# A change to a kernel

A Trainium2 kernel in Tile. Each change is traced through the code before it is run; then its result is given, and at the end why.

## The inputs

From the reference program:

~~~python
D_MODEL = 1024
BATCH = 1
SEQ = 2048
DEPTH = 1
GDN_HEADS = 8
GDN_HEAD_DIM = 128
GDN_WIDTH = GDN_HEADS * GDN_HEAD_DIM
GDN_CONV = 4
CHUNK = 64
CONV_WIDTH = 1024
SHORT_CONV = 3
MIX_WIDTH = GDN_WIDTH + CONV_WIDTH
EPS = 1e-6
PROJ_SPLITS = (
    3 * GDN_WIDTH,
    GDN_WIDTH,
    GDN_HEADS,
    GDN_HEADS,
    CONV_WIDTH,
    CONV_WIDTH,
    CONV_WIDTH,
    CONV_WIDTH,
)
PROJ_WIDTH = sum(PROJ_SPLITS)
kernel_name = "hybrid_gdn_shortconv_block"
_drawn_inputs = setup_inputs
def setup_inputs(seed: int = 0) -> dict:
    key = jax.random.key(seed)
    ks = jax.random.split(key, 12)
    f32 = jnp.float32
    x = jax.random.normal(ks[0], (BATCH, SEQ, D_MODEL), f32)
    norm_in_w = 1.0 + 0.02 * jax.random.normal(ks[1], (DEPTH, D_MODEL), f32)
    w_in = jax.random.normal(ks[2], (DEPTH, D_MODEL, PROJ_WIDTH), f32) * D_MODEL ** -0.5
    conv_qkv_w = jax.random.normal(ks[3], (DEPTH, GDN_CONV, 3 * GDN_WIDTH), f32) * GDN_CONV ** -0.5
    A_log = jnp.log(jax.random.uniform(ks[4], (DEPTH, GDN_HEADS), f32, minval=1.0, maxval=16.0))
    dt = jnp.exp(jax.random.uniform(ks[5], (DEPTH, GDN_HEADS), f32,
                                    minval=math.log(1e-3), maxval=math.log(1e-1)))
    dt_bias = dt + jnp.log(-jnp.expm1(-dt))
    gdn_norm_w = 1.0 + 0.02 * jax.random.normal(ks[6], (DEPTH, GDN_HEAD_DIM), f32)
    conv_w = jax.random.normal(ks[7], (DEPTH, SHORT_CONV, CONV_WIDTH), f32) * SHORT_CONV ** -0.5
    conv_b = 0.01 * jax.random.normal(ks[8], (DEPTH, CONV_WIDTH), f32)
    w_out = jax.random.normal(ks[9], (DEPTH, MIX_WIDTH, D_MODEL), f32) * MIX_WIDTH ** -0.5
    final_norm_w = 1.0 + 0.02 * jax.random.normal(ks[10], (D_MODEL,), f32)
    return {"x": x, "norm_in_w": norm_in_w, "w_in": w_in, "conv_qkv_w": conv_qkv_w,
            "A_log": A_log, "dt_bias": dt_bias, "gdn_norm_w": gdn_norm_w,
            "conv_w": conv_w, "conv_b": conv_b, "w_out": w_out,
            "final_norm_w": final_norm_w}
def setup_inputs(seed=0):
    import zlib
    import numpy as np
    out = dict(_drawn_inputs(seed))
    spreads = {}
    factors = {'norm_in_w': 2.811, 'gdn_norm_w': 7.763, 'conv_b': 8.0, 'final_norm_w': 2.923}
    for name, (base, spread) in spreads.items():
        noise = np.random.default_rng([zlib.crc32(name.encode()), seed]).standard_normal(out[name].shape)
        drawn = base * np.exp(spread * noise) if base else spread * noise
        out[name] = jnp.asarray(drawn.astype(out[name].dtype))
    for name, factor in factors.items():
        out[name] = (out[name] * factor).astype(out[name].dtype)
    return out
~~~

## The kernel

This version passes the check below. Lines that stand in the diff are not repeated here, as marked.

~~~python
import math
from contextlib import ExitStack
import concourse.bass as bass
import concourse.tile as tile
from concourse import mybir
from concourse.masks import make_identity
from concourse._compat import with_exitstack
F32 = mybir.dt.float32
F32R = mybir.dt.float32r
AF = mybir.ActivationFunctionType
ALU = mybir.AluOpType
P = 128
EPS = 1e-6
PSUM = bass.MemoryType.PSUM
DRAM = bass.MemoryType.DRAM
@with_exitstack
def hybrid_layer_kernel(ctx, tc, x, norm_in_w, w_in, conv_qkv_w, A_log, dt_bias, gdn_norm_w,
                        conv_w, conv_b, w_out, final_norm_w, out):
    nc = tc.nc
    PE, ACT, DVE, POOL, SP = nc.tensor, nc.scalar, nc.vector, nc.gpsimd, nc.sync
    T, D = x.shape[-2], x.shape[-1]
    H = A_log.shape[-1]
    G = conv_b.shape[-1] // P
    KD = D // P
    HALF = T // 2
    BLK = min(512, HALF)
    NB = HALF // BLK
    NC = HALF // P
    CB = BLK // P
    KM = H + G
    NW = min(512, D)
    NN = D // NW
    R = H * NC
    xf = x[0]
    w_in, w_out = w_in[0], w_out[0]
    outf = out[0]
    w_in_v = w_in.rearrange("(k p) n -> p k n", p=P)
    w_out_v = w_out.rearrange("(k p) n -> p k n", p=P)
    colq, colk, colv, colz = 0, H * P, 2 * H * P, 3 * H * P
    colba = 4 * H * P
    colb = colba + 2 * H
    colc = colb + G * P
    colh = colc + G * P
    colzc = colh + G * P
    const = ctx.enter_context(tc.tile_pool(name="const", bufs=1))
    dram = ctx.enter_context(tc.tile_pool(name="dram", bufs=1, space=DRAM))
    psd = ctx.enter_context(tc.tile_pool(name="psd", bufs=3, space=PSUM))
    pst = ctx.enter_context(tc.tile_pool(name="pst", bufs=2, space=PSUM))
    psr = ctx.enter_context(tc.tile_pool(name="psr", bufs=2, space=PSUM))
    pso = ctx.enter_context(tc.tile_pool(name="pso", bufs=1, space=PSUM))
    def ps_dense():
        return psd.tile([P, 512], F32, tag="d", name="ps_d")
    def ps_t():
        return pst.tile([P, 512], F32, tag="t", name="ps_t")
    def ps_r():
        return psr.tile([P, 512], F32, tag="r", name="ps_r")
    mixd = dram.tile([T // P, P, KM, P], F32, name="mixd")
    ident = const.tile([P, P], F32, name="ident")
    make_identity(nc, ident)
    ones = const.tile([P, P], F32, name="ones")
    POOL.memset(ones, 1.0)
    incl = const.tile([P, P], F32, name="incl")
    POOL.affine_select(out=incl, in_=ones, pattern=[[1, P]], compare_op=ALU.is_ge, fill=0.0,
                       base=0, channel_multiplier=-1)
    after = const.tile([P, P], F32, name="after")
    POOL.affine_select(out=after, in_=ones, pattern=[[-1, P]], compare_op=ALU.is_ge, fill=0.0,
                       base=-1, channel_multiplier=1)
    mid = const.tile([P, P], F32, name="mid")
    POOL.affine_select(out=mid, in_=ones, pattern=[[0, P]], compare_op=ALU.is_ge, fill=0.0,
                       base=P // 2 - 1, channel_multiplier=-1)
    cent = const.tile([P, P], F32, name="cent")
    DVE.tensor_tensor(cent, incl, mid, op=ALU.subtract)
    ncent = const.tile([P, P], F32, name="ncent")
    DVE.tensor_tensor(ncent, mid, incl, op=ALU.subtract)
    half_pow = const.tile([P, max(NC, 8)], F32, name="half_pow")
    POOL.memset(half_pow, 0.5)
    nhalf_pow = const.tile([P, max(NC, 8)], F32, name="nhalf_pow")
    POOL.memset(nhalf_pow, -0.5)
    n1, n2, n3 = 4 * 3 * H, 3 * G, G
    rows_a = const.tile([P, P], F32, name="rows_a")
    rows_b = const.tile([P, P], F32, name="rows_b")
    POOL.memset(rows_a, 0.0)
    POOL.memset(rows_b, 0.0)
    SP.dma_start(rows_b[0:KD, :], norm_in_w[0].rearrange("(t c) -> t c", c=P))
    SP.dma_start(rows_b[KD:KD + 1, :], gdn_norm_w)
    SP.dma_start(rows_a[0:n1, :], conv_qkv_w[0].rearrange("j (t c) -> (j t) c", c=P))
    SP.dma_start(rows_a[n1:n1 + n2, :], conv_w[0].rearrange("j (t c) -> (j t) c", c=P))
    SP.dma_start(rows_a[n1 + n2:n1 + n2 + n3, :], conv_b[0].rearrange("(t c) -> t c", c=P))
    cols_a = const.tile([P, P], F32, name="cols_a")
    cols_b = const.tile([P, 16], F32, name="cols_b")
    pw = ps_t()
    PE.transpose(pw[:, 0:P], rows_a, ident)
    PE.transpose(pw[:, P:2 * P], rows_b, ident)
    DVE.tensor_copy(cols_a, pw[:, 0:P])
    DVE.tensor_copy(cols_b, pw[:, P:P + 16])
    def wq(j, t):
        i = j * 3 * H + t
        return cols_a[:, i:i + 1]
    def wc(j, t):
        i = n1 + j * G + t
        return cols_a[:, i:i + 1]
    def bc(t):
        i = n1 + n2 + t
        return cols_a[:, i:i + 1]
    gnw = cols_b[:, KD:KD + 1]
    nexpA = const.tile([P, H], F32, name="nexpA")
    dtb = const.tile([P, H], F32, name="dtb")
    SP.dma_start(nexpA, A_log.to_broadcast([P, H]))
    SP.dma_start(dtb, dt_bias.to_broadcast([P, H]))
    ACT.activation(nexpA, nexpA, AF.Exp)
    DVE.tensor_scalar(nexpA, nexpA, -1.0, None, op0=ALU.mult)
    S_all = const.tile([P, H, P], F32, name="S_all")
    Wt = [const.tile([P, NC, P], F32, name=f"Wt{i}") for i in range(2)]
    for w in Wt:
        POOL.memset(w, 0.0)
    Vt = const.tile([P, NC, 64], F32, name="Vt")
    POOL.memset(Vt, 0.0)
    halo = const.tile([P, 3 * H, 3], F32, name="halo")
    POOL.memset(halo, 0.0)
    halo_c = const.tile([P, G, 2], F32, name="halo_c")
    POOL.memset(halo_c, 0.0)
    with ExitStack() as main:
# ... lines 123 to 214 stand in the diff
            DVE.tensor_tensor(s, e, ab, op=ALU.mult)
            z = small("z2")
# ... lines 217 to 293 stand in the diff
            for b in range(NB):
                sl = slice(b * CB, (b + 1) * CB)
                pk = ps_t()
                for i in range(CB):
                    PE.transpose(pk[:, i * P:(i + 1) * P], kq[:, b * CB + i, 0, :], ident)
                for i in range(CB):
# ... lines 300 to 313 stand in the diff
                    c = c0 + i
                    PE.matmul(pq[:, i * 256:(i + 1) * 256], kq[:, c, 0, :],
                              kq[:, c].rearrange("p a i -> p (a i)"), start=True, stop=True)
                for i in range(2):
                    c = c0 + i
                    DVE.scalar_tensor_tensor(
# ... lines 320 to 325 stand in the diff
                SP.dma_start(nd[a].rearrange("c r x -> r c x"), NA[r0:r0 + 32, :, 0, r0:r0 + 32])
# ... lines 327 to 346 stand in the diff
                for i in range(CB):
                    c = b * CB + i
# ... lines 349 to 354 stand in the diff
                for i in range(CB):
# ... lines 356 to 377 stand in the diff
                              W[p1:p1 + 32, c, p1:p1 + 32], start=True, stop=True)
                    if a == 0:
                        PE.matmul(pq[p1:p1 + 32, c * 32:(c + 1) * 32], W[p1:p1 + 32, c, p1:p1 + 32],
                                  Q[p1:p1 + 32, c, 0:32], start=True, stop=True)
                DVE.tensor_copy(W[p0:p0 + 32, :, p1:p1 + 32],
                                pq[p0:p0 + 32, 0:N1].rearrange("p (c i) -> p c i", i=32))
# ... lines 384 to 406 stand in the diff
                    c = b * CB + i
                    first = half == 0 and c == 0
                    r = sm.tile([P, P], F32, tag="r", name="r")
                    if first:
                        DVE.tensor_scalar(r, vp[:, c, :], -1.0, None, op0=ALU.mult)
                    else:
                        pa = ps_r()
# ... lines 414 to 493 stand in the diff
        fnw = wo.tile([P, D], F32, name="fnw")
        SP.dma_start(fnw, final_norm_w.rearrange("(a d) -> a d", a=1).to_broadcast([P, D]))
        wh, wl = [], []
        for k in range(KM):
            raw = mp.tile([P, D], F32, tag="wor", name="wor")
            SP.dma_start(raw, w_out_v[:, k, :])
            a = wo.tile([P, D], F32R, name=f"woh{k}")
            b = wo.tile([P, D], F32R, name=f"wol{k}")
            ACT.activation(a, raw, AF.Copy)
            DVE.tensor_tensor(b, raw, a, op=ALU.subtract)
            wh.append(a)
            wl.append(b)
        for t in range(T // P):
            mr = mp.tile([P, KM, P], F32, tag="mr", name="mr", bufs=1)
            SP.dma_start(mr, mixd[t])
            mh = mp.tile([P, KM, P], F32R, tag="mh", name="mh")
            ml = mp.tile([P, KM, P], F32R, tag="ml", name="ml")
            ACT.activation(mh, mr, AF.Copy)
            DVE.tensor_tensor(ml, mr, mh, op=ALU.subtract)
            xx = mp.tile([P, D], F32, tag="xo", name="xo")
            SP.dma_start(xx, xf[t * P:(t + 1) * P, :])
            for n in range(NN):
                ns = slice(n * NW, (n + 1) * NW)
                ps = ps_dense()[:, 0:NW]
                for k in range(KM):
                    PE.matmul(ps, mh[:, k, :], wh[k][:, ns], start=k == 0, stop=False)
                    PE.matmul(ps, mh[:, k, :], wl[k][:, ns], start=False, stop=False)
                    PE.matmul(ps, ml[:, k, :], wh[k][:, ns], start=False, stop=k == KM - 1)
                DVE.tensor_tensor(xx[:, ns], ps, xx[:, ns], op=ALU.add)
            ss = mp.tile([P, 1], F32, tag="fs", name="fs")
            junk = mp.tile([P, D], F32, tag="wor", name="junkf")
            ACT.activation(junk, xx, AF.Square, accum_out=ss)
            DVE.tensor_scalar(ss, ss, 1.0 / D, EPS, op0=ALU.mult, op1=ALU.add)
            rs = mp.tile([P, 1], F32, tag="fr", name="fr")
            POOL.tensor_tensor(rs, ss, nhalf_pow[:, 0:1], op=ALU.pow)
            DVE.scalar_tensor_tensor(xx, xx, rs, fnw, op0=ALU.mult, op1=ALU.mult)
            SP.dma_start(outf[t * P:(t + 1) * P, :], xx)
_INS = ["x", "norm_in_w", "w_in", "conv_qkv_w", "A_log", "dt_bias", "gdn_norm_w", "conv_w", "conv_b",
        "w_out", "final_norm_w"]
def kernel(**inputs):
    import numpy as _np
    import concourse.bacc as _bacc
    import concourse.tile as _tile
    from concourse import mybir as _mybir
    from concourse.bass_utils import run_bass_kernel_spmd as _run
    nc = _bacc.Bacc("TRN2", target_bir_lowering=False, num_devices=1)
    arrays, args = {}, []
    for name in _INS:
        a = _np.ascontiguousarray(inputs[name])
        arrays[f"in_{name}_dram"] = a
        args.append(nc.dram_tensor(f"in_{name}_dram", a.shape, _mybir.dt.from_np(a.dtype),
                                   kind="ExternalInput").ap())
    shape = inputs["x"].shape
    args.append(nc.dram_tensor("out_0_dram", shape, _mybir.dt.from_np(_np.dtype("float32")),
                               kind="ExternalOutput").ap())
    with _tile.TileContext(nc) as tc:
        hybrid_layer_kernel(tc, *args)
    r = _run(nc, [arrays], core_ids=[0])
    return r.results[0]["out_0_dram"]
~~~

## The check

Each version is built for the chip and then run in the instruction-level simulator with its race detector on. The run must end, and the outputs must be finite and agree with the reference within bounds. A version can fail by a data race, a semaphore race, a deadlock, NaN or inf, wrong values, a read of memory that it has not written, or a refusal by the build. The simulator fills memory that was never written with NaN and refuses most reads of bytes that still belong to an earlier tile. Tile gives a tile its slot at its first write; tiles of one tag take their slots in the order in which the code first writes them, while other ready work may be reordered; a deadlock over slots is found when the kernel is built.

## Change 1, to the kernel above

~~~diff
--- before.py
+++ after.py
@@ -123,92 +123,144 @@
         hp = main.enter_context(tc.tile_pool(name="hp", bufs=1))
         wst = main.enter_context(tc.tile_pool(name="wst", bufs=2))
         sm = main.enter_context(tc.tile_pool(name="sm", bufs=2))
-        tp = main.enter_context(tc.tile_pool(name="tp", bufs=5))
+        tp = main.enter_context(tc.tile_pool(name="tp", bufs=6))
         hd = main.enter_context(tc.tile_pool(name="hd", bufs=1))
+        tasks = []
+        clock = [0]
+        done = set()
+        def spawn(gen, wait=0):
+            tasks.append([clock[0] + wait, gen])
+        def slot():
+            clock[0] += 1
+            for t in list(tasks):
+                if t[0] <= clock[0]:
+                    try:
+                        t[0] = clock[0] + next(t[1])
+                    except StopIteration:
+                        tasks.remove(t)
+        def need(*keys):
+            while not all(k in done for k in keys):
+                yield 1
         def t4(name):
             return tp.tile([P, HALF + 3], F32, tag="t4", name=name)
-        def prep_h(half):
-            xh, xl = {}, {}
-            for b in range(NB):
-                xt = []
+        def norm_x(half, b, out):
+            for i in range(CB):
+                t0 = half * HALF + b * BLK + i * P
+                xx = t4("xx")[:, 0:D]
+                SP.dma_start(xx, xf[t0:t0 + P, :])
+                out.append(xx)
+            yield 2
+            for xx in out:
+                ss = sm.tile([P, 1], F32, tag="ss", name="ss", bufs=4)
+                junk = psd.tile([P, 512], F32, tag="d", name="junk")
+                s2 = sm.tile([P, 2], F32, tag="s2", name="s2", bufs=4)
+                nj = (D + 511) // 512
+                for j in range(nj):
+                    w = min(512, D - j * 512)
+                    ACT.activation(junk[:, 0:w], xx[:, j * 512:j * 512 + w], AF.Square,
+                                   accum_out=s2[:, j:j + 1])
+                if nj == 2:
+                    DVE.tensor_tensor(ss, s2[:, 0:1], s2[:, 1:2], op=ALU.add)
+                    DVE.tensor_scalar(ss, ss, 1.0 / D, EPS, op0=ALU.mult, op1=ALU.add)
+                else:
+                    DVE.tensor_scalar(ss, s2[:, 0:1], 1.0 / D, EPS, op0=ALU.mult, op1=ALU.add)
+                rs = sm.tile([P, 1], F32, tag="rs", name="rs", bufs=4)
+                POOL.tensor_tensor(rs, ss, nhalf_pow[:, 0:1], op=ALU.pow)
+                yield 1
+                DVE.tensor_scalar(xx, xx, rs, None, op0=ALU.mult)
+        def trans_x(b, xt, xs):
+            xh, xl = xs
+            for k in range(KD):
+                pt = ps_t()
                 for i in range(CB):
-                    t0 = half * HALF + b * BLK + i * P
-                    xx = t4("xx")[:, 0:D] if D <= HALF + 3 else tp.tile([P, D], F32, tag="xbig", name="xx")
-                    SP.dma_start(xx, xf[t0:t0 + P, :])
-                    ss = sm.tile([P, 1], F32, tag="ss", name="ss", bufs=4)
-                    junk = wst.tile([P, D], F32, tag="junk", name="junk", bufs=1)
-                    ACT.activation(junk, xx, AF.Square, accum_out=ss)
-                    DVE.tensor_scalar(ss, ss, 1.0 / D, EPS, op0=ALU.mult, op1=ALU.add)
-                    rs = sm.tile([P, 1], F32, tag="rs", name="rs", bufs=4)
-                    POOL.tensor_tensor(rs, ss, nhalf_pow[:, 0:1], op=ALU.pow)
-                    DVE.tensor_scalar(xx, xx, rs, None, op0=ALU.mult)
-                    xt.append(xx)
-                for k in range(KD):
-                    pt = ps_t()
-                    for i in range(CB):
-                        PE.transpose(pt[:, i * P:(i + 1) * P], xt[i][:, k * P:(k + 1) * P], ident)
-                    hh = hp.tile([P, BLK], F32R, tag=f"xh{k}_{b}", name="hh")
-                    hl = hp.tile([P, BLK], F32R, tag=f"xl{k}_{b}", name="hl")
-                    ACT.activation(hh, pt[:, 0:BLK], AF.Copy, scale=cols_b[:, k:k + 1])
-                    DVE.scalar_tensor_tensor(hl, pt[:, 0:BLK], cols_b[:, k:k + 1], hh,
-                                             op0=ALU.mult, op1=ALU.subtract)
-                    xh[k, b], xl[k, b] = hh, hl
-            return xh, xl
-        def load_w(col):
-            raw = wst.tile([P, KD, P], F32, tag="wr", name="raw")
-            SP.dma_start(raw, w_in_v[:, :, col:col + P])
-            wh = wst.tile([P, KD, P], F32R, tag="wh", name="wh")
-            wl = wst.tile([P, KD, P], F32R, tag="wl", name="wl")
-            ACT.activation(wh, raw, AF.Copy)
-            DVE.tensor_tensor(wl, raw, wh, op=ALU.subtract)
-            return wh, wl
+                    PE.transpose(pt[:, i * P:(i + 1) * P], xt[i][:, k * P:(k + 1) * P], ident)
+                hh = hp.tile([P, BLK], F32R, tag=f"xh{k}_{b}", name="hh")
+                hl = hp.tile([P, BLK], F32R, tag=f"xl{k}_{b}", name="hl")
+                ACT.activation(hh, pt[:, 0:BLK], AF.Copy, scale=cols_b[:, k:k + 1])
+                DVE.scalar_tensor_tensor(hl, pt[:, 0:BLK], cols_b[:, k:k + 1], hh,
+                                         op0=ALU.mult, op1=ALU.subtract)
+                xh[k, b], xl[k, b] = hh, hl
+        def run(gen):
+            for _ in gen:
+                pass
+        raws, splits = {}, {}
+        def fetch(i):
+            if i < len(cols):
+                col, ba = cols[i]
+                raw = wst.tile([P, KD, P], F32, tag="wr", name="raw")
+                if ba:
+                    SP.dma_start(raw[:, :, 0:2 * H], w_in_v[:, :, colba:colba + 2 * H])
+                    POOL.memset(raw[:, :, 2 * H:P], 0.0)
+                else:
+                    SP.dma_start(raw, w_in_v[:, :, col:col + P])
+                raws[i] = raw
+        def split(i):
+            if i < len(cols):
+                raw, ba = raws.pop(i), cols[i][1]
+                wh = wst.tile([P, KD, P], F32R, tag="wh", name="wh")
+                ACT.activation(wh, raw, AF.Copy)
+                yield 1
+                if ba:
+                    DVE.tensor_tensor(wh[:, :, 2 * H:4 * H], raw[:, :, 0:2 * H], wh[:, :, 0:2 * H],
+                                      op=ALU.subtract)
+                    wl = None
+                else:
+                    wl = wst.tile([P, KD, P], F32R, tag="wl", name="wl")
+                    DVE.tensor_tensor(wl, raw, wh, op=ALU.subtract)
+                splits[i] = (wh, wl)
+        cur = [0]
+        def next_w():
+            i = cur[0]
+            cur[0] += 1
+            while i not in splits:
+                slot()
+            w = splits.pop(i)
+            fetch(i + 2)
+            spawn(split(i + 1), 1)
+            return w
         def dense(w, b, xs):
             xh, xl = xs
             wh, wl = w
             ps = ps_dense()
+            mm = []
             for k in range(KD):
-                PE.matmul(ps[:, 0:BLK], wh[:, k, :], xh[k, b], start=k == 0, stop=False)
-                PE.matmul(ps[:, 0:BLK], wh[:, k, :], xl[k, b], start=False, stop=False)
-                PE.matmul(ps[:, 0:BLK], wl[:, k, :], xh[k, b], start=False, stop=k == KD - 1)
+                mm += [(wh, k, xh), (wh, k, xl)] + ([(wl, k, xh)] if wl is not None else [])
+            for n, (w_, k, x_) in enumerate(mm):
+                PE.matmul(ps[:, 0:BLK], w_[:, k, :], x_[k, b], start=n == 0, stop=n == len(mm) - 1)
+                if n % 8 == 7 and n + 1 < len(mm):
+                    slot()
             return ps[:, 0:BLK]
         def gates(half, xs):
-            xh, xl = xs
-            raw = wst.tile([P, KD, P], F32, tag="wr", name="raw")
-            SP.dma_start(raw[:, :, 0:2 * H], w_in_v[:, :, colba:colba + 2 * H])
-            POOL.memset(raw[:, :, 2 * H:P], 0.0)
-            wab = wst.tile([P, KD, P], F32R, tag="wh", name="wab")
-            ACT.activation(wab, raw, AF.Copy)
-            DVE.tensor_tensor(wab[:, :, 2 * H:4 * H], raw[:, :, 0:2 * H], wab[:, :, 0:2 * H],
-                              op=ALU.subtract)
+            w = next_w()
             rows = t4("rows")
             for b in range(NB):
-                ps = ps_dense()
-                for k in range(KD):
-                    PE.matmul(ps[:, 0:BLK], wab[:, k, :], xh[k, b], start=k == 0, stop=False)
-                    PE.matmul(ps[:, 0:BLK], wab[:, k, :], xl[k, b], start=False, stop=k == KD - 1)
-                ACT.activation(rows[0:4 * H, b * BLK:(b + 1) * BLK], ps[0:4 * H, 0:BLK], AF.Copy)
+                ps = dense(w, b, xs)
+                ACT.activation(rows[0:4 * H, b * BLK:(b + 1) * BLK], ps[0:4 * H, :], AF.Copy)
+                slot()
+            spawn(gates_post(half, rows), 1)
+        def gates_post(half, rows):
             pt = ps_t()
             for c in range(NC):
                 PE.transpose(pt[:, c * 4 * H:(c + 1) * 4 * H], rows[0:4 * H, c * P:(c + 1) * P],
                              ident[0:4 * H, 0:4 * H])
             ptv = pt[:, 0:NC * 4 * H].rearrange("p (c j) -> p c j", j=4 * H)
-            lo = sm.tile([P, NC, 2 * H], F32, tag="lo", name="lo")
+            lo = sm.tile([P, NC, 2 * H], F32, tag="lo", name="lo", bufs=1)
             DVE.tensor_copy(lo, ptv[:, :, 2 * H:4 * H])
-            def small(name):
-                return sm.tile([P, H, NC], F32, tag=name, name=name)
-            tmp = sm.tile([P, 2 * H, NC], F32, tag="batmp", name="batmp")
+            def small(name, bufs=1):
+                return sm.tile([P, H, NC], F32, tag=name, name=name, bufs=bufs)
+            tmp = sm.tile([P, 2 * H, NC], F32, tag="batmp", name="batmp", bufs=1)
             DVE.tensor_tensor(tmp.rearrange("p h c -> p c h"), ptv[:, :, 0:2 * H], lo, op=ALU.add)
-            beta = small("beta")
-            ACT.activation(beta, tmp[:, 0:H, :], AF.Exp, scale=-1.0)
-            DVE.tensor_scalar(beta, beta, 1.0, None, op0=ALU.add)
-            DVE.reciprocal(beta, beta)
+            yield 1
             y = small("y")
             DVE.tensor_tensor(y, tmp[:, H:2 * H, :], dtb.unsqueeze(2).to_broadcast([P, H, NC]),
                               op=ALU.add)
             ab = small("ab")
             DVE.scalar_tensor_tensor(ab, y, -1.0, y, op0=ALU.mult, op1=ALU.max)
+            beta = small("beta", 2)
+            ACT.activation(beta, tmp[:, 0:H, :], AF.Exp, scale=-1.0)
             e = small("e")
             ACT.activation(e, ab, AF.Exp, scale=-1.0)
+            yield 1
             DVE.tensor_scalar(ab, e, 2.0, None, op0=ALU.add)
             DVE.reciprocal(ab, ab)
             s = small("s")
@@ -217,77 +269,112 @@
             DVE.tensor_tensor(z, s, s, op=ALU.mult)
             p = small("poly")
             DVE.tensor_scalar(p, z, 1.0 / 15, 1.0 / 13, op0=ALU.mult, op1=ALU.add)
+            yield 1
             for d in (11, 9, 7, 5, 3, 1):
                 DVE.tensor_tensor(p, p, z, op=ALU.mult)
                 DVE.tensor_scalar(p, p, 1.0 / d, None, op0=ALU.add)
+            yield 1
             DVE.scalar_tensor_tensor(p, s, 2.0, p, op0=ALU.mult, op1=ALU.mult)
             DVE.scalar_tensor_tensor(p, y, 0.0, p, op0=ALU.max, op1=ALU.add)
             g = small("g")
             DVE.tensor_tensor(g, p, nexpA.unsqueeze(2).to_broadcast([P, H, NC]), op=ALU.mult)
+            DVE.tensor_scalar(beta, beta, 1.0, None, op0=ALU.add)
+            DVE.reciprocal(beta, beta)
+            yield 2
             gv = g.rearrange("p h c -> p (h c)")
             pg = ps_t()
             for i, m in enumerate((incl, after, ones, ncent)):
                 PE.matmul(pg[:, i * R:(i + 1) * R], m, gv, start=True, stop=True)
-            dec = sm.tile([P, 3, H, NC], F32, tag="dec", name="dec")
-            ACT.activation(dec.rearrange("p a h c -> p (a h c)"), pg[:, 0:3 * R], AF.Exp)
-            ngc = small("ngc")
-            DVE.tensor_copy(ngc.rearrange("p h c -> p (h c)"), pg[:, 3 * R:4 * R])
             pr = ps_t()
             PE.matmul(pr[0:R, 0:P], gv, cent, start=True, stop=True)
             PE.matmul(pr[0:R, P:2 * P], gv, incl, start=True, stop=True)
-            grow = sm.tile([R, 2, P], F32, tag="grow", name="grow")
+            yield 1
+            dec = sm.tile([P, 3, H, NC], F32, tag="dec", name="dec")
+            ACT.activation(dec.rearrange("p a h c -> p (a h c)"), pg[:, 0:3 * R], AF.Exp)
+            ngc = small("ngc", 2)
+            DVE.tensor_copy(ngc.rearrange("p h c -> p (h c)"), pg[:, 3 * R:4 * R])
+            grow = sm.tile([R, 2, P], F32, tag="grow", name="grow", bufs=1)
             DVE.tensor_copy(grow[:, 0, :], pr[0:R, 0:P])
             ACT.activation(grow[:, 1, :], pr[0:R, P:2 * P], AF.Exp)
+            yield 1
             gd = dram.tile([2, H, NC, P], F32, tag=f"gd{half}", name="gd")
             SP.dma_start(gd.rearrange("a h c i -> (h c) a i"), grow)
-            return beta, dec, ngc, gd
-        def conv_head(half, h, xs, which, kq, vT):
-            col, t = {"k": (colk, H + h), "q": (colq, h), "v": (colv, 2 * H + h)}[which]
-            col = col + h * P
-            w = load_w(col)
-            raw = t4("craw")
-            POOL.tensor_copy(raw[:, 0:3], halo[:, t, :])
-            for b in range(NB):
-                ps = dense(w, b, xs)
-                ACT.activation(raw[:, 3 + b * BLK:3 + (b + 1) * BLK], ps, AF.Copy)
+            gts[half] = (beta, dec, ngc, gd)
+            done.add(("g", half))
+        gts = {}
+        def conv_post(half, h, t, raw, which, st):
             if half == 0:
-                POOL.tensor_copy(halo[:, t, :], raw[:, HALF:HALF + 3])
+                DVE.tensor_copy(halo[:, t, :], raw[:, HALF:HALF + 3])
             acc = t4("cacc")[:, 0:HALF]
             DVE.tensor_scalar(acc, raw[:, 3:3 + HALF], wq(3, t), None, op0=ALU.mult)
+            yield 1
             for j in (2, 1, 0):
                 DVE.scalar_tensor_tensor(acc, raw[:, j:j + HALF], wq(j, t), acc,
                                          op0=ALU.mult, op1=ALU.add)
-            accv = acc.rearrange("p (c i) -> p c i", i=P)
+                yield 1
             if which == "v":
-                ACT.activation(vT, acc, AF.Silu)
+                ACT.activation(acc, acc, AF.Silu)
+                st["v"] = acc
             else:
-                ACT.activation(kq[:, :, 0 if which == "k" else 1, :], accv, AF.Silu)
-        def dense_head(half, h, xs):
-            kq = hd.tile([P, NC, 2, P], F32, tag="kq", name="kq", bufs=2)
-            vT = hd.tile([P, HALF], F32, tag="vT", name="vT")
+                ACT.activation(st["kq"][:, :, 0 if which == "k" else 1, :],
+                               acc.rearrange("p (c i) -> p c i", i=P), AF.Silu)
+            done.add((which, half, h))
+        def conv_head(half, h, xs, which, st):
+            t = {"k": H + h, "q": h, "v": 2 * H + h}[which]
+            w = next_w()
+            raw = t4("craw")
+            if half == 0:
+                DVE.memset(raw[:, 0:3], 0.0)
+            else:
+                DVE.tensor_copy(raw[:, 0:3], halo[:, t, :])
+            for b in range(NB):
+                ps = dense(w, b, xs)
+                ACT.activation(raw[:, 3 + b * BLK:3 + (b + 1) * BLK], ps, AF.Copy)
+                slot()
+            spawn(conv_post(half, h, t, raw, which, st), 0)
+        def wait_for(*keys):
+            while not all(k in done for k in keys):
+                slot()
+        def head(half, h, xs):
+            idx = half * H + h
+            if idx >= 2:
+                wait_for(("rec", idx - 2))
+            st = {"kq": hd.tile([P, NC, 2, P], F32, tag="kq", name="kq", bufs=2)}
+            for which in ("k", "q", "v"):
+                conv_head(half, h, xs, which, st)
+                if which == "k":
+                    spawn(gdn(half, h, st), 1)
+            return st
+        def zhead(half, h, xs, st):
+            idx = half * H + h
+            if idx:
+                wait_for(*[("on", idx - 1, b) for b in range(NB)], ("mix", idx - 1))
             zs = hd.tile([P, HALF], F32, tag="zs", name="zs")
-            for which in ("k", "q", "v"):
-                conv_head(half, h, xs, which, kq, vT)
-            w = load_w(colz + h * P)
+            w = next_w()
             for b in range(NB):
                 ps = dense(w, b, xs)
                 ACT.activation(zs[:, b * BLK:(b + 1) * BLK], ps, AF.Silu)
-            return kq, vT, zs
-        def gdn_pre(half, h, gt, kq, vT):
-            beta, dec, ngc, gd = gt
+                slot()
+            st["z"] = zs
+            done.add(("z", half, h))
+        def gdn(half, h, st):
+            idx = half * H + h
+            yield from need(("g", half))
+            if idx:
+                yield from need(("na", idx - 1))
+            kq = st["kq"]
+            beta, dec, ngc, gd = gts[half]
             E = hd.tile([P, NC, P], F32, tag="E", name="E")
             SP.dma_start(E, gd[0, h:h + 1].to_broadcast([P, NC, P]))
-            qs = hd.tile([P, NC, P], F32, tag="qs", name="qs")
-            SP.dma_start(qs, gd[1, h:h + 1].to_broadcast([P, NC, P]))
+            yield 2
             POOL.affine_select(out=E, in_=E, pattern=[[0, NC], [1, P]], compare_op=ALU.is_ge,
                                fill=-1e30, base=0, channel_multiplier=-1)
-            for c in range(NC):
-                ACT.activation(E[:, c, :], E[:, c, :], AF.Exp, bias=ngc[:, h, c:c + 1])
+            yield from need(("k", half, h))
+            yield 1
             kss = sm.tile([P, NC], F32, tag="kss", name="kss")
             qss = sm.tile([P, NC], F32, tag="qss", name="qss")
             junk = sm.tile([P, P], F32, tag="junk2", name="junk2", bufs=1)
-            kst = hd.tile([P, NC, P], F32, tag="kst", name="kst")
-            vp = hd.tile([P, NC, P], F32, tag="vp", name="vp", bufs=2)
+            kst = hd.tile([P, NC, P], F32, tag="kst", name="kst", bufs=2)
             cj = sm.tile([P, NC], F32, tag="cj", name="cj")
             ce = sm.tile([P, NC], F32, tag="ce", name="ce")
             rn = sm.tile([P, NC], F32, tag="rn", name="rn")
@@ -300,14 +387,20 @@
                     c = b * CB + i
                     ACT.activation(junk, pk[:, i * P:(i + 1) * P], AF.Square,
                                    accum_out=kss[:, c:c + 1])
+                yield 1
                 DVE.tensor_scalar(rn[:, sl], kss[:, sl], EPS, None, op0=ALU.add)
                 DVE.reciprocal(cj[:, sl], rn[:, sl])
                 DVE.tensor_tensor(cj[:, sl], cj[:, sl], beta[:, h, sl], op=ALU.mult)
                 DVE.tensor_tensor(ce[:, sl], cj[:, sl], dec[:, 1, h, sl], op=ALU.mult)
                 DVE.tensor_tensor(kst[:, sl, :], pk[:, 0:BLK].rearrange("p (c i) -> p c i", i=P),
                                   ce[:, sl].unsqueeze(2).to_broadcast([P, CB, P]), op=ALU.mult)
-                POOL.tensor_tensor(rn[:, sl], rn[:, sl], half_pow[:, 0:CB], op=ALU.pow)
-            NA = hd.tile([P, NC, 2, P], F32, tag="NA", name="NA")
+                yield 1
+            for c in range(NC):
+                ACT.activation(E[:, c, :], E[:, c, :], AF.Exp, bias=ngc[:, h, c:c + 1])
+            POOL.tensor_tensor(rn, rn, half_pow[:, 0:NC], op=ALU.pow)
+            yield from need(("q", half, h))
+            yield 1
+            NA = hd.tile([P, NC, 2, P], F32, tag="NA", name="NA", bufs=2)
             for c0 in range(0, NC, 2):
                 pq = ps_t()
                 for i in range(2):
@@ -320,6 +413,10 @@
                         NA[:, c], pq[:, i * 256:(i + 1) * 256].rearrange("p (a i) -> p a i", a=2),
                         cj[:, c:c + 1], E[:, c, :].unsqueeze(1).to_broadcast([P, 2, P]),
                         op0=ALU.mult, op1=ALU.mult)
+                yield 1
+            done.add(("na", idx))
+            if idx:
+                yield from need(("w", idx - 1))
             nd = dram.tile([4, NC, 32, 32], F32, tag="nd", name="nd", bufs=2)
             for a in range(4):
                 r0 = a * 32
@@ -327,20 +424,16 @@
             npart = 4 * NC
             nb = hd.tile([npart, 32, 32], F32, tag="nb", name="nb")
             SP.dma_start(nb.rearrange("p r x -> p (r x)"), nd.rearrange("a c r x -> (a c) (r x)"))
-            tmp = hd.tile([npart, 16 * 16], F32, tag="nbt", name="nbt")
-            for m in range(30, 0, -1):
-                n = 31 - m
-                tv = tmp[:, 0:m * n].rearrange("p (r x) -> p r x", x=n)
-                POOL.tensor_tensor(tv, nb[:, 0:m, m:m + 1].to_broadcast([npart, m, n]),
-                                   nb[:, m:m + 1, m + 1:32].to_broadcast([npart, m, n]), op=ALU.mult)
-                POOL.tensor_tensor(nb[:, 0:m, m + 1:32], nb[:, 0:m, m + 1:32], tv, op=ALU.subtract)
-            POOL.memset(nb.rearrange("p r x -> p (r x)")[:, 0:1024:33], -1.0)
-            wd = dram.tile([4, NC, 32, 32], F32, tag="wd", name="wd", bufs=2)
-            SP.dma_start(wd.rearrange("a c r x -> (a c) (r x)"), nb.rearrange("p r x -> p (r x)"))
-            W = Wt[h % 2]
-            for a in range(4):
-                r0 = a * 32
-                SP.dma_start(W[r0:r0 + 32, :, r0:r0 + 32], wd[a].rearrange("c r x -> r c x"))
+            W = Wt[idx % 2]
+            spawn(invert(nb, W, ("w", idx)), 3)
+            if idx:
+                yield from need(("rec", idx - 1))
+            qs = hd.tile([P, NC, P], F32, tag="qs", name="qs")
+            SP.dma_start(qs, gd[1, h:h + 1].to_broadcast([P, NC, P]))
+            yield from need(("v", half, h))
+            yield 1
+            vp = hd.tile([P, NC, P], F32, tag="vp", name="vp")
+            vT = st["v"]
             for b in range(NB):
                 sl = slice(b * CB, (b + 1) * CB)
                 pv = ps_t()
@@ -349,6 +442,7 @@
                     PE.transpose(pv[:, i * P:(i + 1) * P], vT[:, c * P:(c + 1) * P], ident)
                 DVE.tensor_tensor(vp[:, sl, :], pv[:, 0:BLK].rearrange("p (c i) -> p c i", i=P),
                                   rn[:, sl].unsqueeze(2).to_broadcast([P, CB, P]), op=ALU.mult)
+                yield 1
                 pq = ps_t()
                 for i in range(CB):
                     PE.transpose(pq[:, i * P:(i + 1) * P], kq[:, b * CB + i, 1, :], ident)
@@ -356,22 +450,29 @@
                     c = b * CB + i
                     ACT.activation(junk, pq[:, i * P:(i + 1) * P], AF.Square,
                                    accum_out=qss[:, c:c + 1])
+                yield 1
             DVE.tensor_scalar(qss, qss, EPS, EPS * P, op0=ALU.add, op1=ALU.mult)
-            POOL.tensor_tensor(qs, qs, kq[:, :, 1, :], op=ALU.mult)
+            DVE.tensor_tensor(qs, qs, kq[:, :, 1, :], op=ALU.mult)
+            yield from need(("w", idx))
             V = Vt
-            for a, q0 in ((0, 0), (1, 32), (2, 0)):
+            for a, q0 in ((0, 0), (2, 0), (1, 32)):
                 r0 = a * 32
                 DVE.transpose(V[r0:r0 + 32, :, q0:q0 + 32], W[r0:r0 + 32, :, r0:r0 + 32])
+            yield 1
             Q = hd.tile([P, NC, 64], F32, tag="Q", name="Q")
             N1 = NC * 32
+            pqs = {}
             for a in (0, 2):
                 p0, p1 = a * 32, a * 32 + 32
-                pq = ps_t()
+                pq = pqs[a] = ps_t()
                 for c in range(NC):
                     PE.matmul(pq[p1:p1 + 32, c * 32:(c + 1) * 32], NA[p0:p0 + 32, c, 0, p1:p1 + 32],
                               V[p0:p0 + 32, c, 0:32], start=True, stop=True)
                 ACT.activation(Q[p1:p1 + 32, :, 0:32],
                                pq[p1:p1 + 32, 0:N1].rearrange("p (c i) -> p c i", i=32), AF.Copy)
+            yield 1
+            for a in (0, 2):
+                p0, p1 = a * 32, a * 32 + 32
                 pq = ps_t()
                 for c in range(NC):
                     PE.matmul(pq[p0:p0 + 32, c * 32:(c + 1) * 32], Q[p1:p1 + 32, c, 0:32],
@@ -384,23 +485,21 @@
                 if a == 0:
                     ACT.activation(V[p1:p1 + 32, :, 0:32],
                                    pq[p1:p1 + 32, 0:N1].rearrange("p (c i) -> p c i", i=32), AF.Copy)
+            yield 1
             pq = ps_t()
             for c in range(NC):
                 PE.matmul(pq[64:128, c * 64:(c + 1) * 64], NA[0:64, c, 0, 64:128], V[0:64, c, :],
                           start=True, stop=True)
             ACT.activation(Q[64:128], pq[64:128, 0:NC * 64].rearrange("p (c i) -> p c i", i=64), AF.Copy)
+            yield 1
             pq = ps_t()
             for c in range(NC):
                 PE.matmul(pq[0:64, c * 64:(c + 1) * 64], Q[64:128, c, :], W[64:128, c, 64:128],
                           start=True, stop=True)
             DVE.tensor_copy(W[0:64, :, 64:128], pq[0:64, 0:NC * 64].rearrange("p (c i) -> p c i", i=64))
-            return NA, W, kst, vp, qs, qss
-        def gdn_rec(half, h, gt, kq, zs, pre):
-            NA, W, kst, vp, qs, qss = pre
-            beta, dec, ngc, gd = gt
+            yield 1
             S = S_all[:, h, :]
             oss = sm.tile([P, NC], F32, tag="oss", name="oss")
-            junk = sm.tile([P, P], F32, tag="junk2", name="junk2", bufs=1)
             for b in range(NB):
                 po = pso.tile([P, CB, P], F32, tag="o", name="po")
                 for i in range(CB):
@@ -414,80 +513,165 @@
                         PE.matmul(pa[:, 0:P], kq[:, c, 0, :], S, start=True, stop=True)
                         DVE.scalar_tensor_tensor(r, pa[:, 0:P], dec[:, 0, h, c:c + 1], vp[:, c, :],
                                                  op0=ALU.mult, op1=ALU.subtract)
+                        PE.matmul(po[:, i, :], qs[:, c, :], S, start=True, stop=False)
+                    yield 1
                     pu = ps_r()
                     PE.matmul(pu[:, 0:P], W[:, c, :], r, start=True, stop=True)
                     u = sm.tile([P, P], F32, tag="u", name="u")
                     ACT.activation(u, pu[:, 0:P], AF.Copy)
-                    if not first:
-                        PE.matmul(po[:, i, :], qs[:, c, :], S, start=True, stop=False)
+                    yield 1
                     pe = ps_r()
                     PE.matmul(pe[:, 0:P], kst[:, c, :], u, start=True, stop=True)
-                    PE.matmul(po[:, i, :], NA[:, c, 1, :], u, start=first, stop=True)
                     if first:
                         DVE.tensor_copy(S, pe[:, 0:P])
                     else:
                         DVE.scalar_tensor_tensor(S, S, dec[:, 2, h, c:c + 1], pe[:, 0:P],
                                                  op0=ALU.mult, op1=ALU.add)
-                sl = slice(b * CB, (b + 1) * CB)
-                for i in range(CB):
-                    c = b * CB + i
-                    ACT.activation(junk, po[:, i, :], AF.Square, accum_out=oss[:, c:c + 1])
-                DVE.scalar_tensor_tensor(oss[:, sl], oss[:, sl], 1.0 / P, qss[:, sl],
-                                         op0=ALU.mult, op1=ALU.add)
-                POOL.tensor_tensor(oss[:, sl], oss[:, sl], nhalf_pow[:, 0:CB], op=ALU.pow)
-                on = hd.tile([P, CB, P], F32, tag="on", name="on")
-                DVE.tensor_tensor(on, po, oss[:, sl].unsqueeze(2).to_broadcast([P, CB, P]), op=ALU.mult)
-                pt = ps_t()
-                for i in range(CB):
-                    PE.transpose(pt[:, i * P:(i + 1) * P], on[:, i, :], ident)
-                mx = hd.tile([P, BLK], F32, tag="mx", name="mx")
-                DVE.scalar_tensor_tensor(mx, pt[:, 0:BLK], gnw, zs[:, b * BLK:(b + 1) * BLK],
-                                         op0=ALU.mult, op1=ALU.mult)
-                t0 = half * NC + b * CB
-                SP.dma_start(mixd[t0:t0 + CB, :, h, :].rearrange("t p i -> p t i"),
-                             mx.rearrange("p (t i) -> p t i", i=P))
+                    PE.matmul(po[:, i, :], NA[:, c, 1, :], u, start=first, stop=True)
+                    yield 1
+                if b == NB - 1:
+                    done.add(("rec", idx))
+                spawn(gdn_post(half, h, b, po, oss, qss, st), 1)
+                yield from need(("on", idx, b))
+        def gdn_post(half, h, b, po, oss, qss, st):
+            sl = slice(b * CB, (b + 1) * CB)
+            idx = half * H + h
+            junk = sm.tile([P, P], F32, tag="junk2", name="junk2", bufs=1)
+            for i in range(CB):
+                c = b * CB + i
+                ACT.activation(junk, po[:, i, :], AF.Square, accum_out=oss[:, c:c + 1])
+            DVE.scalar_tensor_tensor(oss[:, sl], oss[:, sl], 1.0 / P, qss[:, sl],
+                                     op0=ALU.mult, op1=ALU.add)
+            POOL.tensor_tensor(oss[:, sl], oss[:, sl], nhalf_pow[:, 0:CB], op=ALU.pow)
+            yield 1
+            on = hd.tile([P, CB, P], F32, tag="on", name="on")
+            DVE.tensor_tensor(on, po, oss[:, sl].unsqueeze(2).to_broadcast([P, CB, P]), op=ALU.mult)
+            done.add(("on", idx, b))
+            yield from need(("z", half, h))
+            yield 1
+            zs = st["z"]
+            pt = ps_t()
+            for i in range(CB):
+                PE.transpose(pt[:, i * P:(i + 1) * P], on[:, i, :], ident)
+            zb = zs[:, b * BLK:(b + 1) * BLK]
+            DVE.scalar_tensor_tensor(zb, pt[:, 0:BLK], gnw, zb, op0=ALU.mult, op1=ALU.mult)
+            yield 1
+            t0 = half * NC + b * CB
+            SP.dma_start(mixd[t0:t0 + CB, :, h, :].rearrange("t p i -> p t i"),
+                         zb.rearrange("p (t i) -> p t i", i=P))
+            if b == NB - 1:
+                done.add(("mix", idx))
+        def invert(nb, W, key):
+            npart = 4 * NC
+            tmp = hd.tile([npart, 16 * 16], F32, tag="nbt", name="nbt")
+            for m in range(30, 0, -1):
+                n = 31 - m
+                tv = tmp[:, 0:m * n].rearrange("p (r x) -> p r x", x=n)
+                POOL.tensor_tensor(tv, nb[:, 0:m, m:m + 1].to_broadcast([npart, m, n]),
+                                   nb[:, m:m + 1, m + 1:32].to_broadcast([npart, m, n]), op=ALU.mult)
+                POOL.tensor_tensor(nb[:, 0:m, m + 1:32], nb[:, 0:m, m + 1:32], tv, op=ALU.subtract)
+                if m % 2 == 0:
+                    yield 1
+            POOL.memset(nb.rearrange("p r x -> p (r x)")[:, 0:1024:33], -1.0)
+            wd = dram.tile([4, NC, 32, 32], F32, tag="wd", name="wd", bufs=2)
+            SP.dma_start(wd.rearrange("a c r x -> (a c) (r x)"), nb.rearrange("p r x -> p (r x)"))
+            for a in range(4):
+                r0 = a * 32
+                SP.dma_start(W[r0:r0 + 32, :, r0:r0 + 32], wd[a].rearrange("c r x -> r c x"))
+            yield 3
+            done.add(key)
         def conv_group(half, g, xs):
             cs = t4("cs")
-            w = load_w(colc + g * P)
+            w = next_w()
             for b in range(NB):
                 ps = dense(w, b, xs)
                 ACT.activation(cs[:, b * BLK:(b + 1) * BLK], ps, AF.Copy)
-            w = load_w(colh + g * P)
+                slot()
+            w = next_w()
             pp = t4("pp")
-            POOL.tensor_copy(pp[:, 0:2], halo_c[:, g, :])
+            if half == 0:
+                DVE.memset(pp[:, 0:2], 0.0)
+            else:
+                DVE.tensor_copy(pp[:, 0:2], halo_c[:, g, :])
             for b in range(NB):
                 ps = dense(w, b, xs)
                 DVE.tensor_tensor(pp[:, 2 + b * BLK:2 + (b + 1) * BLK], ps,
                                   cs[:, b * BLK:(b + 1) * BLK], op=ALU.mult)
-            if half == 0:
-                POOL.tensor_copy(halo_c[:, g, :], pp[:, HALF:HALF + 2])
+                slot()
             y = t4("yy")[:, 0:HALF]
-            DVE.tensor_scalar(y, pp[:, 2:2 + HALF], wc(2, g), bc(g), op0=ALU.mult, op1=ALU.add)
-            for j in (1, 0):
-                DVE.scalar_tensor_tensor(y, pp[:, j:j + HALF], wc(j, g), y, op0=ALU.mult, op1=ALU.add)
-            w = load_w(colb + g * P)
+            def taps():
+                if half == 0:
+                    DVE.tensor_copy(halo_c[:, g, :], pp[:, HALF:HALF + 2])
+                DVE.tensor_scalar(y, pp[:, 2:2 + HALF], wc(2, g), bc(g), op0=ALU.mult, op1=ALU.add)
+                for j in (1, 0):
+                    yield 1
+                    DVE.scalar_tensor_tensor(y, pp[:, j:j + HALF], wc(j, g), y,
+                                             op0=ALU.mult, op1=ALU.add)
+                done.add(("y", half, g))
+            spawn(taps())
+            w = next_w()
             for b in range(NB):
                 ps = dense(w, b, xs)
+                while ("y", half, g) not in done:
+                    slot()
                 DVE.tensor_tensor(y[:, b * BLK:(b + 1) * BLK], ps, y[:, b * BLK:(b + 1) * BLK],
                                   op=ALU.mult)
-            w = load_w(colzc + g * P)
+                slot()
+            w = next_w()
             zc = t4("zc")[:, 0:HALF]
             for b in range(NB):
                 ps = dense(w, b, xs)
                 ACT.activation(zc[:, b * BLK:(b + 1) * BLK], ps, AF.Silu)
-            DVE.tensor_tensor(y, y, zc, op=ALU.mult)
-            SP.dma_start(mixd[half * NC:(half + 1) * NC, :, H + g, :].rearrange("t p i -> p t i"),
-                         y.rearrange("p (t i) -> p t i", i=P))
+                slot()
+            def fin():
+                DVE.tensor_tensor(y, y, zc, op=ALU.mult)
+                yield 1
+                SP.dma_start(mixd[half * NC:(half + 1) * NC, :, H + g, :].rearrange("t p i -> p t i"),
+                             y.rearrange("p (t i) -> p t i", i=P))
+            spawn(fin())
+        plan = []
         for half in range(2):
-            xs = prep_h(half)
-            gt = gates(half, xs)
+            plan.append(("x", half, 0))
+            plan.append(("ba", half, 0))
             for i in range(max(H, G)):
-                if i < H:
-                    kq, vT, zs = dense_head(half, i, xs)
-                    pre = gdn_pre(half, i, gt, kq, vT)
-                    gdn_rec(half, i, gt, kq, zs, pre)
-                if i < G:
-                    conv_group(half, i, xs)
+                lead = [("h", half, i)] if i < H else []
+                conv = [("c", half, i)] if i < G else []
+                if half == 1 and H > 1 and G == H:
+                    conv = [("c", half, i - 1)] if 1 <= i <= G else []
+                plan += lead + conv + ([("z", half, i)] if i < H else [])
+            if half == 1 and H > 1 and G == H:
+                plan.append(("c", half, G - 1))
+        cols = []
+        for kind, half, i in plan:
+            if kind == "ba":
+                cols.append((colba, True))
+            elif kind == "h":
+                cols += [(c + i * P, False) for c in (colk, colq, colv)]
+            elif kind == "z":
+                cols.append((colz + i * P, False))
+            elif kind == "c":
+                cols += [(c + i * P, False) for c in (colc, colh, colb, colzc)]
+        fetch(0)
+        fetch(1)
+        spawn(split(0))
+        sts = {}
+        for kind, half, i in plan:
+            if kind == "x":
+                xs = ({}, {})
+                for b in range(NB):
+                    xt = []
+                    run(norm_x(half, b, xt))
+                    trans_x(b, xt, xs)
+            elif kind == "ba":
+                gates(half, xs)
+            elif kind == "h":
+                sts[i] = head(half, i, xs)
+            elif kind == "z":
+                zhead(half, i, xs, sts[i])
+            elif kind == "c":
+                conv_group(half, i, xs)
+        while tasks:
+            slot()
     with ExitStack() as tail:
         wo = tail.enter_context(tc.tile_pool(name="wo", bufs=1))
         mp = tail.enter_context(tc.tile_pool(name="mp", bufs=2))
~~~

### Trace

1. Hunks in order.
- `tp` goes from 5 to 6 slots of tag `t4`. A Python scheduler appears (`tasks`, `clock`, `done`, `spawn`, `slot`, `need`) that interleaves instruction emission.
- `norm_x` and `trans_x` replace `prep_h`; `junk` becomes a PSUM tile of tag `d`.
- `fetch`, `split` and `next_w` prefetch weights (tags `wr`, `wh`, `wl`). `dense` calls `slot()` inside the matmul chain.
- `gates_post` becomes a task; several `sm` tags drop to bufs=1; `pg` and `pr` (tag `t`) are live together.
- `conv_post` and `conv_head`: V output stays in a `t4` tile, and halos move to DVE.
- `gdn` merges pre and rec; `kst` and `NA` get 2 slots, `vp` gets 1, and `Wt` is indexed by `idx % 2`.
- `gdn_post` is a separate task with its own `junk2` tile (bufs=1), `on`, and an in-place `zb`.
- `invert` is a task. `conv_group` spawns `taps` and `fin`. A plan drives all of it.

2. Numbers: HALF=1024, BLK=512, NB=2, CB=4, NC=8, KD=8, H=G=8. A normal column has 24 matmuls per block, so `n % 8 == 7 and n + 1 < len(mm)` fires twice; with the slot after evacuation that is 3 per block and 6 per column. The `ba` column has 16 matmuls, hence 1 + 1 per block.

3. `norm_x`: does `junk` in PSUM hold? The loop writes 512 columns of fp32 twice, one bank, by ACT. Two accumulators land in `s2[:, 0:1]` and `s2[:, 1:2]`, and DVE adds them before scaling. All bytes read are written. The four `xx` tiles of a block fit in six slots.

4. Weights: `fetch(0)`, `fetch(1)`, `split(0)`. `next_w` for i pops splits[i], fetches i+2 and spawns `split(i + 1)`. At i=0, raw 0 has been read by its split, so raw 2 takes its slot. `wh` has two slots: column i in use, i+1 being split. For `ba`, `wl = None` and columns 2H:4H are rewritten after the ACT copy. These names are all bound before use.

5. Can the Python waits run forever? `zhead` idx waits for `on` and `mix` of idx-1; `mix` needs `("z", half, h)` of idx-1, emitted earlier. `head` idx waits for `("rec", idx - 2)`, which needs only older columns. `gdn` waits on `na`, `w` and `rec` of idx-1. These are all backward, so emission ends.

6. Is a two-slot resource overwritten early? `Wt[idx % 2]`, `kq`, `kst` and `NA` of idx are written only by tasks spawned after `wait_for(("rec", idx - 2))`. `E` is taken after `("na", idx - 1)`, once the last NA read of E is emitted. Those close. `pqs` is filled, and no printed line reads it.

7. `t4` pressure: V of head h stays live until its transposes, which follow `("rec", idx - 1)`. `zhead` of h-1 waits for rec of h-2, so V of h-1 is normally read before `conv_group` h starts. At most V plus `cs`, `pp`, `yy`, `zc` and a short-lived `craw` compete for six slots.

8. `junk2` has one slot (`bufs=1`). Who holds it, and for how long? In `gdn`, `junk` is one tile used in two places: the kss squares after `pk`, and the qss squares after `pq`, which come after `yield from need(("rec", idx - 1))`. In `gdn_post` another `junk2` tile is created and written. Question: can a `gdn_post` of head h-1 fall between the two uses in head h?

9. Slots counted for heads 0 and 1, with c0 the clock when `gdn` 0 is spawned.
- k conv_post runs five steps, done about c0+5. The q column ends at c0+6, and q is done near c0+11.
- NA takes 13 to 16; `invert` starts near 20, yields 15 times (m = 30, 28, …, 2), then `yield 3`: `w` is done near 38.
- V, Q and the block merges take about six slots; the recurrence starts near 43. Block 0 has 4 chunks of 3 yields, to about 55; block 1 ends near 70. Delay from the gates only moves these later.
- `gdn` 1 is spawned after q, v (12), the conv group (24), z (6) and head 1's k (6): c0+48. Its k is done near 53, and `pk` squares with its `junk` begin near 54.
So head 1's `junk` is first written about 15 slots before `gdn_post(0, 0, 1)` (near 71). Whether it also precedes `gdn_post` of block 0 (near 56) is close, but block 1 does not depend on it.

10. Slot-by-slot from s, when gdn 0 does `done.add(("rec", idx))` for block 1 and spawns the post at s+1.
- s or s+1: gdn 1 passes `need(("rec", 0))`, then `yield 1`.
- Next slots: gdn 1 emits pv of block 0, then `pq` of block 0 with its squares, then pv and `pq` of block 1, one per slot.
- The post, at s+1: `ACT.activation(junk, po[:, i, :], ...)`; s+2: `on`, with z of head 0 already done near c0+42; s+3: `pt = ps_t()` and transposes of `on`.
- gdn 1's `pq` of block 1 comes at s+4 or later, after that `pt`.

11. Dependencies now.
- The post's `junk` needs the only `junk2` slot, held by gdn 1's `junk`, first written earlier. It is released only after all its accesses, the last being qss squares of block 1.
- Those squares read `pq` of block 1, a tile of tag `t`.
- Tiles of tag `t` are first written in code order, so `pq` of block 1 follows the post's `pt`.
- `pt` is written from `on`, which reads `oss`, which the post's squares produce while writing `junk`.
That closes a ring: post junk → junk of gdn 1 → `pq` → `pt` → `on` → post junk.

12. Could reordering open the ring? The qss squares have no data need on the post, and could move ahead, but their `pq` cannot take a `t` slot before `pt`. Two `t` slots do not help, as the order is what binds. The old code finished the gdn_pre `junk` before gdn_rec made its own, so no such overlap existed there.

13. Other places: `on` has one slot, but z of the same head is emitted before its second block in the counts above, so its transposes can precede it. `zb` in place has one PSUM input and one SBUF input, legal for DVE. `pg` and `pr` fill both `t` slots, and their readers on ACT and DVE need no further `t` tile. The first-chunk path with `start=first` keeps its group whole: for other chunks the `qs` matmul starts it.

14. Weighing: numbers and operands hold. The one fault is the `junk2` slot held by head h across the post of head h-1, first met between heads 0 and 1 and fixed by emission order. The build is forecast to find a cycle over slots. The doubt is whether the tag order on `t` binds exactly as read.

Verdict before the run: it deadlocks (chance of passing: 14 in 100).

### Result

The version deadlocked.

~~~text
DeadlockException: Deadlock detected!
Tile qs_1762 (needed by I-1763, InstDMACopy from kernel.py::432) is waiting for a slot of tag 'qs' (without tag= or offset=, a tile's tag is its name) of pool 'hd' (bufs=1); all of that tag's slots are held by qs_825.
Tile E_2254 (needed by I-2255, InstDMACopy from kernel.py::368) is waiting for a slot of tag 'E' (without tag= or offset=, a tile's tag is its name) of pool 'hd' (bufs=1); all of that tag's slots are held by E_1361.
Tile junk2_1497 (needed by I-1498, InstActivation from kernel.py::542) is waiting for a slot of tag 'junk2' (without tag= or offset=, a tile's tag is its name) of pool 'sm' (bufs=1); all of that tag's slots are held by junk2_1440.
Tile po_1530 (needed by I-1535, InstMatmult from kernel.py::516) is waiting for a slot of tag 'o' of pool 'pso' (bufs=1); all of that tag's slots are held by po_1269.
Tile zs_2013 (needed by I-2050, InstActivation from kernel.py::356) is waiting for a slot of tag 'zs' (without tag= or offset=, a tile's tag is its name) of pool 'hd' (bufs=1); all of that tag's slots are held by zs_1120.
Tile kq_2147 (needed by I-2317, InstActivation from kernel.py::319) is waiting for a slot of tag 'kq' (without tag= or offset=, a tile's tag is its name) of pool 'hd' (bufs=2); all of that tag's slots are held by kq_1254, kq_433.
Tile wh_3058 (needed by I-3059, InstActivation from kernel.py::201) is waiting for a slot of tag 'wh' (without tag= or offset=, a tile's tag is its name) of pool 'wst' (bufs=2); all of that tag's slots are held by wh_2842, wh_2919.
Tile raw_3126 (needed by I-3127, InstDMACopy from kernel.py::195) is waiting for a slot of tag 'wr' of pool 'wst' (bufs=2); all of that tag's slots are held by raw_2907, raw_3041.
Tile ps_d_2965 (needed by I-2966, InstMatmult from kernel.py::229) is waiting for a slot of tag 'd' of pool 'psd' (bufs=3); all of that tag's slots are held by ps_d_2016, ps_d_2072, ps_d_2909.
[cut]
~~~

## Trying a fix

Steps 8 to 11 found the fault: `junk2_1497`, written by the post's square, waits for `junk2_1440`, the tile of `gdn` 1. The wait of `po_1530` for `po_1269` makes it the post of block 0, which step 9 left open. `gdn` needs a fresh tile per square.

~~~diff
--- before.py
+++ after.py
@@ -374,5 +374,4 @@
             kss = sm.tile([P, NC], F32, tag="kss", name="kss")
             qss = sm.tile([P, NC], F32, tag="qss", name="qss")
-            junk = sm.tile([P, P], F32, tag="junk2", name="junk2", bufs=1)
             kst = hd.tile([P, NC, P], F32, tag="kst", name="kst", bufs=2)
             cj = sm.tile([P, NC], F32, tag="cj", name="cj")
@@ -386,4 +385,5 @@
                 for i in range(CB):
                     c = b * CB + i
+                    junk = sm.tile([P, P], F32, tag="junk2", name="junk2", bufs=1)
                     ACT.activation(junk, pk[:, i * P:(i + 1) * P], AF.Square,
                                    accum_out=kss[:, c:c + 1])
@@ -449,4 +449,5 @@
                 for i in range(CB):
                     c = b * CB + i
+                    junk = sm.tile([P, P], F32, tag="junk2", name="junk2", bufs=1)
                     ACT.activation(junk, pq[:, i * P:(i + 1) * P], AF.Square,
                                    accum_out=qss[:, c:c + 1])
~~~

No `junk2` tile in `gdn` now lives across a `yield`, so a post or the next head's `gdn` finds the slot's last use already emitted. The tag keeps one slot, so no space is added. Recounted in emission order, `t4`, `wr`, `wh`, `on`, `zs` and `po` stay within their slots; `pg`, `pr` and `pk` outlive a yield, but their readers need no later `t` tile. A second ring or a numeric fault hidden until now remains the doubt. Chance of passing: 81 in 100.

The patched version passed the check.

The pass confirms that one `junk2` slot is enough once each square in `gdn` takes its own tile, and shows no second fault behind the ring; the patched version was not run on a chip. The patch cures the fault. It gives up no part of the change. With one slot the squares keep their code order, all of them on ACT. The two loops were not tested separately, so the need for each hunk is not proven.

## Why change 1 failed

A slot is held until its tile's last access, and by the check's text the tiles of one tag are first written in code order. A tile kept across a `yield` therefore must not have a last access that depends on another task's wait for its slot; here tag `t` supplied that dependence. In the kernel before the change, `gdn_pre` finished with its `junk` before `gdn_rec` made its own.

On a chip. The build stops while the instructions are being ordered, so no program exists and nothing reaches a chip.

The trace in hindsight. Steps 8, 10 and 11 decided it, with the order of events from step 9, and that much holds.

Step 9 gives the conv group 24 slots, but it takes 25, since its loop `while ("y", half, g) not in done:` spends one more. Recounted, head 1's first squares fall at c0+55 and block 0's post at c0+57, so block 0 already jams. Step 9 left that open ("is close") and step 10 followed block 1; the ring is the same. Step 14's doubt about tag order on `t` is settled in favour of the reading by the check's text, and the deadlock agrees, though the printed part of the message names no tile of that tag.

Step 7's `t4` count is loose, since it leaves out the `cacc` tiles of the k and q columns; the patched version passed with six slots.

To carry over. When straight-line code becomes interleaved tasks, check each tile that a task keeps across a yield: if another task may first write a tile of that tag in between with no slot free, see whether the holder's last access depends on that task, also through the write order of another shared tag.
